# A change to a kernel

A Trainium2 kernel in Tile. Each change is traced through the code before it is run; then its result is given, and at the end why.

## The inputs

From the reference program:

~~~python
D_MODEL = 1024
BATCH = 1
SEQ = 1024
DEPTH = 2
GRID_W = 64
CTX_LEN = 256
N_EVEN = (DEPTH + 1) // 2
N_ODD = DEPTH // 2
D_FF = 4 * D_MODEL
N_MOD = 6
EPS = 1e-6
F32 = jnp.float32
MLA_HEADS = 8
MLA_NOPE = 64
MLA_ROPE = 32
MLA_V = 64
MLA_QK = MLA_NOPE + MLA_ROPE
MLA_Q_RANK = 3 * D_MODEL // 8
MLA_KV_RANK = D_MODEL // 4
ROPE_THETA = 10000.0
Q_BLOCK = 128
GLA_HEADS = 4
GLA_DK = 64
GLA_DV = 128
GLA_GATE_RANK = 16
GLA_GATE_NORM = 16.0
GLA_CHUNK = 64
GDN_HEADS = 8
GDN_DK = 64
GDN_DV = 128
GDN_CONV = 3
GDN_CHUNK = 64
EVEN_SPLITS = (MLA_Q_RANK, MLA_KV_RANK, MLA_ROPE,
               GLA_HEADS * GLA_DK, GLA_HEADS * GLA_DK, GLA_HEADS * GLA_DV, GLA_HEADS * GLA_DV,
               2 * GLA_GATE_RANK)
EVEN_IN = 2240
MIX_WIDTH = MLA_HEADS * MLA_V + GLA_HEADS * GLA_DV
GDN_QKV = 2 * GDN_HEADS * GDN_DK + GDN_HEADS * GDN_DV
ODD_SPLITS = (GDN_QKV, GDN_HEADS * GDN_DV, 2 * GDN_HEADS, 2 * GDN_HEADS)
ODD_IN = 3104
GDN_WIDTH = GDN_HEADS * GDN_DV
def setup_inputs(seed: int = 0) -> dict:
    key = jax.random.key(seed)
    ks = iter(jax.random.split(key, 40))
    nrm = lambda shape, scale: jax.random.normal(next(ks), shape, F32) * scale
    gain = lambda shape: 1.0 + 0.05 * jax.random.normal(next(ks), shape, F32)
    d = D_MODEL
    dt = jnp.exp(jax.random.uniform(next(ks), (N_ODD, 2, GDN_HEADS), F32, np.log(1e-3), np.log(1e-1)))
    return {
        "x": nrm((BATCH, SEQ, d), 1.0),
        "c": nrm((BATCH, d), 1.0),
        "ctx": nrm((BATCH, CTX_LEN, d), 1.0),
        "c_ctx": nrm((d,), 1.0),
        "ada_w": nrm((DEPTH, d, N_MOD * d), 0.5 * d ** -0.5),
        "ada_b": nrm((DEPTH, N_MOD * d), 0.02),
        "norm1_w": gain((DEPTH, d)),
        "norm2_w": gain((DEPTH, d)),
        "mlp_w1": nrm((DEPTH, d, D_FF), d ** -0.5),
        "mlp_w2": nrm((DEPTH, D_FF, d), D_FF ** -0.5),
        "even_w_in": nrm((N_EVEN, d, EVEN_IN), d ** -0.5),
        "mla_q_norm": gain((N_EVEN, MLA_Q_RANK)),
        "mla_w_uq": nrm((N_EVEN, MLA_Q_RANK, MLA_HEADS * MLA_QK), MLA_Q_RANK ** -0.5),
        "mla_kv_norm": gain((N_EVEN, MLA_KV_RANK)),
        "mla_w_ukv": nrm((N_EVEN, MLA_KV_RANK, MLA_HEADS * (MLA_NOPE + MLA_V)), MLA_KV_RANK ** -0.5),
        "gla_gate_up": nrm((N_EVEN, 2, GLA_GATE_RANK, GLA_HEADS * GLA_DK), GLA_GATE_RANK ** -0.5),
        "gla_gate_bias": nrm((N_EVEN, 2, GLA_HEADS * GLA_DK), 0.1),
        "gla_o_norm": gain((N_EVEN, GLA_DV)),
        "even_w_out": nrm((N_EVEN, MIX_WIDTH, d), MIX_WIDTH ** -0.5),
        "gdn_w_in": nrm((N_ODD, d, ODD_IN), d ** -0.5),
        "gdn_conv_w": nrm((N_ODD, GDN_CONV, GDN_QKV), GDN_CONV ** -0.5),
        "gdn_a_log": jnp.log(jax.random.uniform(next(ks), (N_ODD, 2, GDN_HEADS), F32, 1.0, 16.0)),
        "gdn_dt_bias": dt + jnp.log(-jnp.expm1(-dt)),
        "gdn_o_norm": gain((N_ODD, GDN_DV)),
        "gdn_w_out": nrm((N_ODD, GDN_WIDTH, d), GDN_WIDTH ** -0.5),
        "final_norm": gain((d,)),
    }
def setup_inputs(seed=0):
    import zlib
    import numpy as np
    out = dict(_drawn_inputs(seed))
    spreads = {}
    factors = {'ctx': 2.806,
     'c_ctx': 2.895,
     'mla_q_norm': 8.0,
     'mla_w_uq': 3.226,
     'mla_kv_norm': 8.0,
     'gla_gate_bias': 8.0,
     'gla_o_norm': 7.385,
     'gdn_o_norm': 27.253,
     'norm2_w': 3.581}
    for name, (base, spread) in spreads.items():
        noise = np.random.default_rng([zlib.crc32(name.encode()), seed]).standard_normal(out[name].shape)
        drawn = base * np.exp(spread * noise) if base else spread * noise
        out[name] = jnp.asarray(drawn.astype(out[name].dtype))
    for name, factor in factors.items():
        out[name] = (out[name] * factor).astype(out[name].dtype)
    return out
~~~

## The kernel

This version passes the check below. Parts that the changes do not touch are left out, as marked.

~~~python
from contextlib import ExitStack
import numpy as np
import concourse.bass as bass
import concourse.tile as tile
from concourse import mybir
from concourse._compat import with_exitstack
F32 = mybir.dt.float32
F32R = mybir.dt.float32r
I32 = mybir.dt.int32
AF = mybir.ActivationFunctionType
ALU = mybir.AluOpType
AX = mybir.AxisListType
PSUM = bass.MemoryType.PSUM
DRAM = bass.MemoryType.DRAM
D = 1024
KD = D // 128
LAT = 1024
CTX = 256
T = LAT + CTX
NT = T // 128
# ... lines 21 to 24 left out
BLOCKS = [(0, 512), (512, 512), (1024, 256)]
# ... lines 26 to 28 left out
def hybrid_backbone(ctx: ExitStack, tc: tile.TileContext, a, out, taps=None):
    nc = tc.nc
    taps = taps or {}
    V, S, G, PE = nc.vector, nc.scalar, nc.gpsimd, nc.tensor
    def pool(stack, name, bufs=1, **kw):
        return stack.enter_context(tc.tile_pool(name=name, bufs=bufs, reuse_waits="tile", **kw))
# ... lines 35 to 42 left out
    def after(ins, prev):
        if prev is not None:
            tc.add_manual_dep(ins.ins, prev.ins.name,
                              mybir.DependencyInfo(mybir.DependencyClass.NoSync, mybir.DependencyReason.DATA), reason="order")
        return ins
# ... lines 48 to 73 left out
    def lane(gen, weight=1.0, front=False):
        lanes.insert(0 if front else len(lanes), (gen, weight))
        return gen
    cc = const.tile([128, KD, 2], F32, name="cc")
    nc.sync.dma_start(out=cc, in_=a["cc"])
    ident = const.tile([128, 128], F32, name="ident")
    nc.sync.dma_start(out=ident, in_=a["ident"])
# ... lines 81 to 87 left out
    S.activation(out=sc, in_=cc, func=AF.Silu)
# ... lines 89 to 92 left out
    def ada_lane(l, mods, cols, wpool, accpool, ppool, ptag, wait=1):
        nj = cols // 128
        for m in mods:
            for u in range(m * D // cols, (m + 1) * D // cols):
# ... lines 97 to 106 left out
                for _ in range(wait):
                    yield None
                pt = ppool.tile([128, nj, 2], F32, name="adat", tag=ptag)
                for j in range(nj):
                    for c in range(2):
                        PE.matmul(pt[:, j, c:c + 1], acc[c][:, j * 128:(j + 1) * 128], ones, start=True, stop=True)
                us = slice(u * nj, (u + 1) * nj)
                V.tensor_tensor(out=mod[l][:, us, :], in0=pt, in1=adab[:, l, us].unsqueeze(2).to_broadcast([128, nj, 2]), op=ALU.add)
# ... lines 115 to 117 left out
    def ada_first(m, half, wpool, ypool, ppool):
        u = 2 * m + half
        py = ppool.tile([128, 512], F32, name="py", tag="q")
# ... lines 121 to 125 left out
        V.tensor_copy(out=y[:2], in_=py[:2])
        pt = ppool.tile([128, 4, 2], F32, name="adat", tag="q")
        for j in range(4):
            PE.matmul(pt[:, j, :], y[:2, j * 128:(j + 1) * 128], ident[:2, :2], start=True, stop=True)
        us = slice(u * 4, u * 4 + 4)
        V.tensor_tensor(out=mod[0][:, us, :], in0=pt, in1=adab[:, 0, us].unsqueeze(2).to_broadcast([128, 4, 2]), op=ALU.add)
        if m == 1:
            ada_scales(0, 0, slice(4 * half, 4 * half + 4))
    def ada_scales(l, which, ks=slice(0, KD)):
# ... lines 135 to 138 left out
    def split(src, hi, lo, lo_eng, hi_scale=None):
        if hi_scale is None:
            S.copy(out=hi, in_=src)
# ... lines 142 to 144 left out
    def load_w(src, wp, n=1024, wbufs=None, eng=None, sp=None):
        st = (sp or wp).tile([128, n], F32, name="wst", tag="wst", **({"bufs": wbufs} if wbufs else {}))
# ... lines 147 to 151 left out
    def mm3(ps, hi_w, lo_w, hi_x, lo_x, first, last):
        PE.matmul(ps, hi_w, hi_x, start=first, stop=False)
        PE.matmul(ps, hi_w, lo_x, start=False, stop=False)
        PE.matmul(ps, lo_w, hi_x, start=False, stop=last)
# ... lines 156 to 165 left out
    def rsqrt_small(p, ssq, n, dim, gain=1.0):
        m, m2, t, y = (p.tile([128, n], F32, name=x, tag=x) for x in ("rs_m", "rs_m2", "rs_t", "rs_y"))
        s0 = p.tile([128, n], I32, name="rs_s", tag="rs_s")
        g2 = gain * gain
        V.tensor_scalar(out=m, in0=ssq, scalar1=-0.5 / (dim * g2), scalar2=-0.5 * EPS / g2, op0=ALU.mult, op1=ALU.add)
        V.tensor_scalar(out=s0, in0=m.bitcast(I32), scalar1=-0.5, scalar2=1597463007.0 - 2.0 ** 22 - 2.0 ** 30, op0=ALU.mult, op1=ALU.add)
        V.tensor_scalar(out=m2, in0=m, scalar1=3.375, scalar2=None, op0=ALU.mult)
        r = s0.bitcast(F32)
        V.tensor_tensor(out=t, in0=r, in1=r, op=ALU.mult)
        V.tensor_tensor(out=t, in0=t, in1=m, op=ALU.mult)
        V.scalar_tensor_tensor(out=t, in0=t, scalar=5.0 / 3.0, in1=t, op0=ALU.add, op1=ALU.mult)
        V.scalar_tensor_tensor(out=y, in0=t, scalar=1.25, in1=r, op0=ALU.add, op1=ALU.mult)
        V.tensor_tensor(out=t, in0=y, in1=y, op=ALU.mult)
        V.tensor_tensor(out=t, in0=t, in1=m2, op=ALU.mult)
        V.scalar_tensor_tensor(out=y, in0=t, scalar=2.25, in1=y, op0=ALU.add, op1=ALU.mult)
        return y
    def rsqrt_pool(p, ssq, n, dim):
        m, t, u, y = (p.tile([128, n], F32, name=x, tag=x) for x in ("rp_m", "rp_t", "rp_u", "rp_y"))
        s0 = p.tile([128, n], I32, name="rp_s", tag="rp_s")
        G.tensor_scalar(out=m, in0=ssq, scalar1=-0.5 / dim, scalar2=-0.5 * EPS, op0=ALU.mult, op1=ALU.add)
        G.tensor_scalar(out=s0, in0=m.bitcast(I32), scalar1=-0.5, scalar2=1597463007.0 - 2.0 ** 22 - 2.0 ** 30, op0=ALU.mult, op1=ALU.add)
        r = s0.bitcast(F32)
        for _ in range(3):
# ... lines 189 to 194 left out
    def stat_lane(hs, c0, n, tp, small, pp, ptag, dim, inc=False, engs=(V, G)):
        acc = []
        for i, h in enumerate(hs):
            sq = tp.tile([128, 512], F32, name="sq", tag="t")
            S.activation(out=sq[:, :n], in_=h[:, c0:c0 + n], func=AF.Square)
            if len(acc) < (1 if inc else 2) or (inc and i == len(hs) - 1):
                acc.append(sq)
# ... lines 202 to 205 left out
        for _ in range(2 if inc else 1):
# ... lines 207 to 209 left out
        last = None
        for t in range(nt):
            for i, x in enumerate(acc):
                last = after(PE.matmul(st[:, t:t + 1], x[:, t * 128:(t + 1) * 128], ones, start=(i == 0), stop=(i == len(acc) - 1)), last)
        r = rsqrt_small(small, st[:, :nt], nt, dim)
        yield 1.2
        return r
    def spread(r, nt, pp, ptag):
        rb = pp.tile([128, 512], F32, name="rb", tag=ptag)
        for t in range(nt):
            PE.matmul(rb[:, t * 128:(t + 1) * 128], r[:, t:t + 1].to_broadcast([128, 128]), ident, start=True, stop=True)
# ... lines 221 to 224 left out
    def norm_lane(hs, c0, n, A, B, dst, tp, small, pp, ptag, r=None, inc=False, rb=None, ks=range(KD)):
        c = 0 if c0 < LAT else 1
        if r is None and rb is None:
            r = yield from stat_lane(hs, c0, n, tp, small, pp, ptag, D, inc)
# ... lines 229 to 232 left out
        for k in ks:
            hi, lo = dst(k)
            t1 = tp.tile([128, 512], F32, name="nt1", tag="t")
            V.scalar_tensor_tensor(out=t1[:, :n], in0=hs[k][:, c0:c0 + n], scalar=A[:, k, c:c + 1], in1=rb[:, :n],
# ... lines 237 to 245 left out
    class Act:
        def __init__(self):
            self.t = {}
        def add(self, p, nm, blocks):
            for c0, n in blocks:
                self.t[c0] = (n, [p.tile([128, n], F32R, name=f"{nm}h{c0}_{k}") for k in range(KD)],
                              [p.tile([128, n], F32R, name=f"{nm}l{c0}_{k}") for k in range(KD)])
        def at(self, k, c0, n):
# ... lines 254 to 257 left out
    d_gs = [dram.tile([128, T], F32, name=f"d_gs{i}") for i in range(4)]
# ... lines 259 to 263 left out
    d_mix = [dram.tile([128, T], F32, name=f"d_mix{i}") for i in range(KD)]
# ... lines 265 to 267 left out
    keep = pool(e0, "keep", side="right")
    small_t = keep.tile([128, T], F32, name="small_t")
    cq = [keep.tile([128, T], F32, name=f"cq{i}") for i in range(3)]
    ckv = [keep.tile([128, T], F32, name=f"ckv{i}") for i in range(2)]
    ksm = pool(e0, "ksm", side="right")
    lssq = ksm.tile([128, 2, NT], F32, name="lssq")
    mn_w = const.tile([128, 5], F32, name="mn_w")
    nc.sync.dma_start(out=mn_w, in_=a["mla_nw"])
    gst = ExitStack()
    ADAW = 1.3
    gla = {}
    def gla_gates(g):
        for h in range(4):
            while h and ("kn", h - 1) not in gla:
                yield None
            ab = g.sb.tile([128, T], F32, name="gab")
            mn = g.sb.tile([128, T], F32, name="gmn")
            for (c0, n) in BLOCKS:
# ... lines 286 to 296 left out
            for z in range(2):
                p0 = slice(64 * z, 64 * z + 64)
                st = -1 if z else 1
                V.tensor_tensor_scan(out=b[p0, ::st], data0=g.cm[p0], data1=mn[p0, ::st],
                                     initial=0.0, op0=ALU.mult, op1=ALU.add)
                yield 1.4
            E_ = mn
            S.activation(out=E_, in_=b, func=AF.Exp, scale=1.0 / 16.0)
            S.activation(out=b, in_=b, func=AF.Exp, scale=-1.0 / 16.0)
            yield None
            while h and ("out", h - 1) not in gla:
                yield None
# ... lines 309 to 323 stand in the diff
                pt = g.pp.tile([128, 4, 128], F32, name="pt", tag="p")
                for i in range(m):
# ... lines 326 to 332 stand in the diff
        k = g.sb.tile([128, T], F32, name="gk")
        for z in range(2):
            nc.sync.dma_start(out=q[64 * z:64 * z + 64], in_=d_gq[h // 2][r0:r0 + 64, :])
            nc.sync.dma_start(out=k[64 * z:64 * z + 64], in_=d_gk[h // 2][r0:r0 + 64, :])
        v = g.sb.tile([128, NT, 128], F32, name="gvt")
# ... lines 338 to 432 stand in the diff
        g = Gla()
# ... lines 434 to 440 stand in the diff
        nc.sync.dma_start(out=g.gb, in_=a["gb"])
        g.on = gc.tile([128, 1], F32, name="gon")
        nc.sync.dma_start(out=g.on, in_=a["gla_on"])
        g.cm = gc.tile([128, T], F32, name="cm")
        G.memset(g.cm, 1.0)
        G.memset(g.cm[:, 0::64], 0.0)
        g.mk = gc.tile([128, 2, 128], F32, name="mk")
        nc.sync.dma_start(out=g.mk, in_=a["gmask"])
        gla_load(g, 0)
        lane(gla_gates(g), 2.0)
        lane(gla_main(g), 2.0)
    with ExitStack() as e1:
        ap_ = pool(e1, "a0")
# ... lines 454 to 460 stand in the diff
                for w, (_, dst) in zip(ws, chunks):
                    ps = pp.tile([128, 512], F32, name="ps", tag="p")
                    group(ps, n, KD, lambda k: colk(w, k), lambda k: a0.at(k, c0, n), rate, every)
                    dst(c0, n, ps)
                if between:
                    between(b)
        evp = pool(e1, "evd", 2)
        def to_dram(dst, func=None):
            def f(c0, n, ps):
                t = evp.tile([128, 512], F32, name="evt", tag="evt")
                if func is None:
# ... lines 472 to 476 left out
        def to_sb(dst):
            return lambda c0, n, ps: S.copy(out=dst[:, c0:c0 + n], in_=ps[:, :n])
        with ExitStack() as e2:
            xp = pool(e2, "x0")
            tmp = pool(e2, "tmp0", 5)
            small = pool(e2, "sm0", 2)
            xs = [xp.tile([128, T], F32, name=f"x{k}") for k in range(KD)]
            def load_x(b):
                c0, n = BLOCKS[b]
                for k in range(KD):
                    nc.sync.dma_start(out=xs[k][:, c0:c0 + n], in_=a["xT"][k * 128:(k + 1) * 128, c0:c0 + n])
            def norm0(b, **kw):
                c0, n = BLOCKS[b]
                return norm_lane(xs, c0, n, A1[0], mod[0][:, 0:8, :], lambda k: a0.at(k, c0, n), tmp, small, pp, "p", **kw)
            c0, n = BLOCKS[0]
            first = [(0, to_sb(small_t)), (1, to_dram(d_gq[0])), (3, to_dram(d_gk[0]))]
            pq = pool(e2, "ppq", 3, space=PSUM)
# ... lines 494 to 501 left out
            pss = [pp.tile([128, 512], F32, name="ps", tag="p") for _ in range(2)]
            for half in range(2):
# ... lines 504 to 510 left out
                for k in range(4 * half, 4 * half + 4):
                    for w, ps in zip(ws0, pss):
                        mm3(ps[:, :n], *colk(w, k), *a0.at(k, c0, n), k == 0, k == KD - 1)
            e3.close()
            wx = pool(e2, "wx", 1)
            ws0.append(load_w(a["ewT"][3], wx))
            for (_, dst), ps in zip(first, pss):
                dst(c0, n, ps)
            nl = lane(norm0(1, r=r1))
            dense0(first[2:], BLOCKS[:1], 0.8, 1.6, None, ws0[2:])
            complete(nl)
            lane(norm0(2))
            dense0(first, BLOCKS[1:2], 0.8, 1.6, None, ws0)
            drain()
            dense0(first, BLOCKS[2:], 0.8, 1.6, None, ws0)
        with ExitStack() as e2:
            aw = pool(e2, "aw1", 5, side="right")
            ac = pool(e2, "ac1", 2, side="right")
            ada = lane(ada_lane(0, (2, 3, 4), 512, aw, ac, pp, "p", 2), ADAW)
            wn = pool(e2, "wn0", 1)
            def dense_N(dst):
                his, los = [], []
                for q in range(4):
# ... lines 534 to 538 left out
                    his.append(hi)
                    los.append(lo)
                for t in range(NT):
                    ps = pp.tile([128, 512], F32, name="ps", tag="p")
                    for k in range(KD):
                        hx, lx = a0.at(k, t * 128, 128)
# ... lines 545 to 550 left out
            dense0([(2, to_dram(d_gq[1]))], BLOCKS, 0.9)
            dense0([(4, to_dram(d_gk[1]))], BLOCKS, 0.9)
            def gv_out(t, ps):
                v = evp.tile([128, 512], F32, name="evt", tag="evt")
                S.copy(out=v, in_=ps)
# ... lines 556 to 559 left out
        def lat_stat(j, i, c0, n, sq):
            yield None
            t0, nt = c0 // 128, n // 128
# ... lines 563 to 565 left out
            dst = lssq[:, j, t0:t0 + nt]
# ... lines 567 to 571 left out
        def latent_lane(j, hs, w0, dim):
            yield None
            r = rsqrt_small(ksm, lssq[:, j], NT, dim)
            yield 1.5
            yield None
            for (c0, n) in BLOCKS:
                rb = pp.tile([128, 512], F32, name="ps", tag="p")
                for t in range(n // 128):
                    PE.matmul(rb[:, t * 128:(t + 1) * 128], r[:, c0 // 128 + t:c0 // 128 + t + 1].to_broadcast([128, 128]), ident,
                              start=True, stop=True)
                for i, x in enumerate(hs):
# ... lines 583 to 585 left out
        def latent(j, i, hs):
            def f(c0, n, ps):
                S.copy(out=hs[i][:, c0:c0 + n], in_=ps[:, :n])
                sq = evp.tile([128, 512], F32, name="evt", tag="evt")
                S.activation(out=sq[:, :n], in_=ps[:, :n], func=AF.Square)
                lane(lat_stat(j, i, c0, n, sq), front=True)
            dense0([((5, 8)[j] + i, f)], BLOCKS, 0.8, 1.6)
            if i == len(hs) - 1:
                pump(0.1)
                pump(0.1)
                lane(latent_lane(j, hs, (0, 3)[j], (384, 256)[j]))
# ... lines 597 to 609 stand in the diff
                nc.sync.dma_start(out=taps[nm][i], in_=dd[i])
    el = ExitStack()
    hip = pool(el, "hip")
    cqh = [hip.tile([128, T], F32R, name=f"cqh{i}") for i in range(3)]
    ckh = [hip.tile([128, T], F32R, name=f"ckh{i}") for i in range(2)]
    cql = [hip.tile([128, T], F32R, name=f"cql{i}") for i in range(3)]
    ckl = [hip.tile([128, T], F32R, name=f"ckl{i}") for i in range(2)]
    wp = pool(el, "wa", 2)
    def proj(m, nm, kt, xh, xl, w, pp, tag):
        hi, lo = w
        for (c0, n) in BLOCKS:
            ps = pp.tile([128, 512], F32, name="S", tag=tag)
            for k in range(kt):
                mm3(ps[:, :n], hi[:, k * 128:(k + 1) * 128], lo[:, k * 128:(k + 1) * 128],
                    xh[k][:, c0:c0 + n], xl[k][:, c0:c0 + n], k == 0, k == kt - 1)
            yield c0, n, ps[:, :n]
    with ExitStack() as e2:
        rp = pool(e2, "rope")
        cosT = rp.tile([128, LAT], F32, name="cosT")
        sinT = rp.tile([128, LAT], F32, name="sinT")
        nc.scalar.dma_start(out=cosT, in_=a["cosT"])
        nc.scalar.dma_start(out=sinT, in_=a["sinT"])
        tmp = pool(e2, "tmpq", 2)
        pp = pool(e2, "ppq", 5, space=PSUM)
        wv = [load_w(a["ukvv"][:, k * 512:(k + 1) * 512], wp, 512) for k in range(2)]
        for hs, hh, hl in ((ckv, ckh, ckl), (cq, cqh, cql)):
            for (c0, n) in BLOCKS:
                for i, x in enumerate(hs):
                    split(x[:, c0:c0 + n], hh[i][:, c0:c0 + n], hl[i][:, c0:c0 + n], (V, G)[i % 2])
        for (c0, n) in BLOCKS:
            cs = slice(c0, c0 + n)
            kp, k2 = (tmp.tile([32, 512], F32, name=x, bufs=1)[:, :n] for x in ("kp", "k2"))
            if c0 < LAT:
                V.tensor_tensor(out=kp, in0=small_t[0:32, cs], in1=cosT[0:32, cs], op=ALU.mult)
                V.tensor_tensor(out=k2, in0=small_t[32:64, cs], in1=sinT[32:64, cs], op=ALU.mult)
                G.tensor_tensor(out=kp, in0=kp, in1=k2, op=ALU.add)
            else:
                G.tensor_copy(out=kp, in_=small_t[0:32, cs])
            kph, kpl = (tmp.tile([32, 512], F32R, name=x, bufs=1)[:, :n] for x in ("kph", "kpl"))
            split(kp, kph, kpl, G)
            G.dma_start(out=d_kp[0][:, cs], in_=kph)
            G.dma_start(out=d_kp[1][:, cs], in_=kpl)
        for t in range(NT):
            ps = pp.tile([128, 512], F32, name="pv", tag="p")
            x0 = slice(t * 128, (t + 1) * 128)
# ... lines 655 to 660 left out
            S.copy(out=vo, in_=ps)
            nc.sync.dma_start(out=d_v[t * 128:(t + 1) * 128, :], in_=vo)
            pump(1.3)
        for g in range(2):
            wpe = [load_w(a["uq"][4 + g + 2 * i], wp, 384, eng=V) for i in range(2)]
            for (c0, n, p1), (_, _, p2) in zip(*(proj(0, "uq", 3, cqh, cql, w, pp, "p") for w in wpe)):
# ... lines 667 to 674 left out
                else:
                    S.copy(out=pef[:, :n], in_=p1)
# ... lines 677 to 683 left out
    gst.close()
    e0.close()
    ea = ExitStack()
    at = pool(ea, "at", side="right")
    Kh = [at.tile([97, T], F32R, name=f"Kh{i}") for i in range(3)]
    Kl = [at.tile([97, T], F32R, name=f"Kl{i}") for i in range(3)]
    Qh = [[at.tile([97, n], F32R, name=f"Qh{i}_{c0}") for c0, n in BLOCKS] for i in range(3)]
    Ql = [[at.tile([97, n], F32R, name=f"Ql{i}_{c0}") for c0, n in BLOCKS] for i in range(3)]
    Vh = [at.tile([128, NT, 128], F32R, name=f"Vh{i}") for i in range(3)]
    Vl = [at.tile([128, NT, 64], F32R, name=f"Vl{i}") for i in range(3)]
    identr = at.tile([128, 128], F32R, name="identr")
    S.copy(out=identr, in_=ident)
    for i in range(3):
        S.copy(out=Kh[i][96:97, :], in_=ident[96:97, 96:97].to_broadcast([1, T]))
        S.activation(out=Kl[i][96:97, :], in_=ident[96:97, 96:97].to_broadcast([1, T]), func=AF.Copy, scale=0.0)
        for q in Ql[i]:
            S.activation(out=q[96:97, :], in_=ident[96:97, 96:97].to_broadcast([1, q.shape[1]]), func=AF.Copy, scale=0.0)
        V.tensor_copy(out=Vh[i][:, :, 64:128], in_=ones.unsqueeze(1).to_broadcast([128, NT, 64]))
        G.dma_start(out=Kh[i][64:96, :], in_=d_kp[0])
        G.dma_start(out=Kl[i][64:96, :], in_=d_kp[1])
# ... lines 704 to 707 left out
    def stage_pools():
        apool = pool(act1_stack, "actA")
        mix.add(apool, "mx", BLOCKS[:1])
        wm[0] = pool(act1_stack, "wm", 3)
        lp[0] = pool(elp, "lo0", 3)
    def prep0(k, b, eng):
        c0, n = BLOCKS[b]
        x = lp[0].tile([128, 512], F32, name="mx_in")
        nc.sync.dma_start(out=x[:, :n], in_=d_mix[k][:, c0:c0 + n])
        if k < 4:
            r = lp[0].tile([128, 512], F32, name="mx_r", bufs=lp[1])
# ... lines 719 to 721 left out
        split(x[:, :n], *mix.at(k, c0, n), eng)
    with ExitStack() as e2:
        vp = pool(e2, "vp", 1, side="right")
        Pp = pool(e2, "Pp", 6, side="right")
        op_ = pool(e2, "op", 2, side="right")
        small = pool(e2, "sma", 4, side="right")
        ppS = pool(e2, "ppS", 5, space=PSUM)
        ppA = pool(e2, "ppA", 2, space=PSUM)
        ppR = pool(e2, "ppR", 1, space=PSUM)
        def pair_ops(m):
            sl = [(2 * m + i) % 3 for i in range(2)]
            wk, wq = load_w(a["ukvk"][m], wp, 256, eng=G if m else V), load_w(a["uq"][m], wp, 384, eng=G if m else V)
            vf = vp.tile([128, NT, 128], F32, name="vf")
# ... lines 735 to 754 left out
        def max_ops(hd, b):
            c0, n = BLOCKS[b]
            kb = BLOCKS if b < 2 else BLOCKS[2:]
# ... lines 758 to 769 left out
            for qt in range(n // 128):
                PE.matmul(pr[:, qt * 128:(qt + 1) * 128], mr[:, qt:qt + 1].to_broadcast([128, 128]), identr, start=True, stop=True)
            S.activation(out=qh[96:97, :], in_=pr[96:97, :n], func=AF.Copy, scale=-1.0)
            yield
        def pv(st):
            hd, b, j, last, ph, pl = st
            c0, n = BLOCKS[b]
# ... lines 777 to 780 left out
            PE.matmul(o[:, :n], vh[:, j, :], ph[:, :n], start=(j == (0 if b < 2 else NTL)), stop=False, skip_group_check=True)
            PE.matmul(o[0:64, :n], vl[:, j, :], ph[:, :n], start=False, stop=False, skip_group_check=True)
            PE.matmul(o[:, :n], vh[:, j, :], pl[:, :n], start=False, stop=last, skip_group_check=True)
            if last:
                ot = op_.tile([65, 512], F32, name="ot")
                S.copy(out=ot[:, :n], in_=o[0:65, :n])
                r0 = 64 * (hd % 2)
                nc.sync.dma_start(out=d_sum[hd:hd + 1, c0:c0 + n], in_=ot[64:65, :n])
                nc.sync.dma_start(out=d_mix[hd // 2][r0:r0 + 64, c0:c0 + n], in_=ot[0:64, :n])
                if hd % 2:
                    rcps.append(rcp_ops(hd // 2, c0, n))
        def rcp_ops(m, c0, n):
            w = n // 64
            sm = small.tile([128, 8], F32, name="sm")
            for i in range(2):
                nc.sync.dma_start(out=sm[64 * i:64 * i + 64, :w], in_=d_sum[2 * m + i, c0:c0 + n].rearrange("(q w) -> q w", w=w))
            for _ in range(3):
                yield
            sq = small.tile([128, 8], F32, name="sq")
            V.reciprocal(out=sq[:, :w], in_=sm[:, :w])
# ... lines 801 to 805 left out
        for hd in range(8):
            for b in range(3):
                ks = range(NT) if b < 2 else range(NTL, NT)
                steps += [(hd, b, j, j == NT - 1) for j in ks]
# ... lines 810 to 813 left out
        for _ in jobs:
            next(pj, None)
        jobs = []
        for hd, b, j, last in steps:
# ... lines 818 to 821 left out
            c0, n = BLOCKS[b]
            ps = ppS.tile([128, 512], F32, name="S", tag="S")
            ko = slice(j * 128, (j + 1) * 128)
# ... lines 825 to 829 left out
            if j % 2:
                S.copy(out=ph[:, :n], in_=P_[:, :n])
# ... lines 832 to 844 left out
            for x in list(rcps):
                if next(x, 1):
                    rcps.remove(x)
            if (hd, b, j) == (7, 2, NT - 1):
                prep0(3, 0, G)
            for _ in range(2):
                if jobs and next(jobs[0], 1):
                    jobs.pop(0)
            pend.append((hd, b, j, last, ph, pl))
# ... lines 854 to 862 left out
    hp = pool(hp_stack, "hres", side="right")
    h = [hp.tile([128, T], F32, name=f"h{k}") for k in range(KD)]
    def norm_of(l, A, row, act, c0, n, pools, **kw):
        return norm_lane(h, c0, n, A[l], mod[l][:, row:row + 8, :], lambda k: act.at(k, c0, n), *pools, **kw)
    def out_proj(l, wname, passes, mix, prep, base, act, add, stack, wp, w, span, sp=None):
        ws = list(w)
        tp = pool(stack, "to", 5)
        small = pool(stack, "smo", 1)
        pp = pool(stack, "ppo", 3, space=PSUM)
        pn = pool(stack, "ppn", 2, space=PSUM)
        for f in prep[0]:
            f()
        for i, blks in enumerate(passes):
            stats = []
            todo = list(prep[i + 1]) if i + 1 < len(passes) else []
            cs = slice(blks[0][0], blks[-1][0] + blks[-1][1])
# ... lines 879 to 908 left out
    def mlp(l, blocks, tail_blocks, act, lanes_in, tail, wp, then=None):
        groups = [2] * 16 if then else [2] * 14 + [1, 3]
        ntok = blocks[-1][0] + blocks[-1][1]
        with ExitStack() as e1:
# ... lines 913 to 940 left out
            done = 0
            for g, ng in enumerate(groups):
                last = g == len(groups) - 1
# ... lines 944 to 1016 left out
    with ExitStack() as e1:
        pp = pool(e1, "pp1d", 4, space=PSUM)
# ... lines 1019 to 1027 left out
        with ExitStack() as e2:
# ... lines 1029 to 1064 left out
            def qk_lane(y, nt, gain, m, key):
                yield None
                nat = cv.tile([128, NT, 128], F32, name="nat", tag="nat")
                ssq = small.tile([128, NT, 2], F32, name="ssq")
                for t0 in range(0, nt, 4):
                    n = min(4, nt - t0)
                    pt = ptp.tile([128, 4, 128], F32, name="pt", tag="t")
# ... lines 1072 to 1088 left out
                for t0 in range(0, nt, 4):
                    n = min(4, nt - t0)
                    pt = ptp.tile([128, 4, 128], F32, name="pt", tag="t")
# ... lines 1092 to 1096 left out
            def v_lane(y, hh):
                yield None
                vn = cv.tile([128, NT, 128], F32, name="vn", tag="nat")
                for t0 in range(0, NT, 4):
                    n = min(4, NT - t0)
                    pt = ptp.tile([128, 4, 128], F32, name="pt", tag="t")
# ... lines 1103 to 1124 left out
            beta, nbeta, gcum, eg, bek, ge, neg = (gate_tile(x) for x in ("beta", "nbeta", "gcum", "eg", "bek", "ge", "neg"))
# ... lines 1126 to 1128 left out
            for c0 in range(0, NC, 10):
# ... lines 1130 to 1133 left out
                for hp_ in range(2):
                    rr = slice(64 * hp_, 64 * hp_ + 64)
# ... lines 1136 to 1172 left out
            def decay_lane():
                for s, m in enumerate(sets):
# ... lines 1175 to 1177 left out
                    for z in range(2):
# ... lines 1179 to 1185 left out
                        for i in range(2):
                            pG = ptp.tile([128, 8, 64], F32, name="pG", tag="t")
                            PE.matmul(pG, tri[:, 2, :], R[:, 8 * i:8 * i + 8].rearrange("p h f -> p (h f)"), start=True, stop=True)
                            if m < 4:
                                gi = g_[:, 8 * i:8 * i + 8].unsqueeze(2).to_broadcast([128, 8, 64])
                                V.tensor_tensor(out=Nm[:, z, 8 * i:8 * i + 8], in0=pG, in1=gi, op=ALU.subtract)
                            else:
                                gi = g_[:, 2 * i:2 * i + 2].unsqueeze(3).to_broadcast([128, 2, 4, 64])
# ... lines 1194 to 1217 left out
            def inv_lane():
                for m in sets:
# ... lines 1220 to 1222 left out
                    def prod(j, dst):
                        for i in range(2):
                            pk = ptp.tile([128, 8, 64], F32, name="pk", tag="t")
                            for c in range(8):
                                for hp_ in range(2):
                                    rr = slice(64 * hp_, 64 * hp_ + 64)
# ... lines 1229 to 1327 left out
        def window(name, n, i, engs):
            w = wpools[i].tile([128, 4, n, 128], F32, name=name)
            for hp_ in range(2):
                rr, cc_ = slice(64 * hp_, 64 * hp_ + 64), slice(64 - 64 * hp_, 128 - 64 * hp_)
# ... lines 1332 to 1341 left out
        def load_x(n=99):
            while xorder and xfree and n:
# ... lines 1344 to 1346 left out
                cs = slice(4 * w, 4 * w + 4)
                for hp_ in range(2):
                    rr = slice(64 * hp_, 64 * hp_ + 64)
# ... lines 1350 to 1353 left out
        def load_y(m, z, w):
# ... lines 1355 to 1357 left out
            cs = slice(4 * w, 4 * w + 4)
            k = slice(0, 2) if w < 4 else 0
            for hp_ in range(2):
                rr = slice(64 * hp_, 64 * hp_ + 64)
# ... lines 1362 to 1397 left out
    def prep1(m, g, gl, ptp):
        p0 = (512, 0, 256, 768)[g]
# ... lines 1400 to 1403 left out
        pt = ptp.tile([128, 4, 128], F32, name="pt", tag="pt")
# ... lines 1405 to 1418 left out
    with ExitStack() as e1:
# ... lines 1420 to 1425 left out
        xfree.extend(xwindow(1, j, (G, G)) for j in range(2))
# ... lines 1427 to 1429 left out
        def scan_round(items, prev):
            pa = [ps_.tile([128, 3, 128], F32, name="pa", tag="pa") for _ in items]
# ... lines 1432 to 1476 left out
                        V.scalar_tensor_tensor(out=S2, in0=it["S"], scalar=ge[it["s1"]], in1=pS[it["i"]], op0=ALU.mult, op1=ALU.add)
# ... lines 1478 to 1577 left out
def prep(inputs):
# ... lines 1579 to 1594 left out
    cq, ckv, kpe, gq, gk, gv, gg, gl = (w[:, o[i]:o[i + 1]] for i in range(8))
# ... lines 1596 to 1613 left out
    cs = np.repeat(np.cos(ang)[:, :, None, :], 2, 2).reshape(LAT, 32)
# ... lines 1615 to 1627 left out
    sm = np.concatenate([w[:, 3072:3104], np.zeros((D, 96), f)], 1)
# ... lines 1629 to 1651 left out
~~~

## The check

Each version is built for the chip and then run in the instruction-level simulator with its race detector on. The run must end, and the outputs must be finite and agree with the reference within bounds. A version can fail by a data race, a semaphore race, a deadlock, NaN or inf, wrong values, a read of memory that it has not written, or a refusal by the build. The simulator fills memory that was never written with NaN and refuses most reads of bytes that still belong to an earlier tile. Tile gives a tile its slot at its first write; tiles of one tag take their slots in the order in which the code first writes them, while other ready work may be reordered; a deadlock over slots is found when the kernel is built.

## Change 1, to the kernel above

~~~diff
--- before.py
+++ after.py
@@ -309,15 +309,18 @@
             ge = g.sm.tile([128, 20], F32, name="gge")
             V.tensor_copy(out=ge[0:64], in_=E_[0:64, 63::64])
             V.tensor_copy(out=ge[64:128], in_=E_[64:128, 0::64])
+            gi = g.sm.tile([128, 20], F32, name="ggi")
+            V.tensor_copy(out=gi[0:64, 0:4], in_=ge[0:64, 16:20])
+            V.tensor_copy(out=gi[0:64, 4:20], in_=ge[0:64, 0:16])
+            V.tensor_copy(out=gi[64:128], in_=ge[64:128, ::-1])
             q, k, v = gla["load", h]
             V.scalar_tensor_tensor(out=q, in0=q, scalar=0.125, in1=E_, op0=ALU.mult, op1=ALU.mult)
             V.tensor_tensor(out=k, in0=k, in1=b, op=ALU.mult)
+            gla["qk", h] = True
             yield 3.0
             V.tensor_tensor(out=b.rearrange("p (c i) -> p c i", i=64), in0=k.rearrange("p (c i) -> p c i", i=64),
                             in1=ge.unsqueeze(2).to_broadcast([128, 20, 64]), op=ALU.mult)
             yield 1.4
-            while h and ("done", h - 1) not in gla:
-                yield None
             kn = g.sb.tile([128, NT, 128], F32, name="gkn", tag="gkn")
             for t0 in (0, 4, 8):
                 m = min(4, NT - t0)
@@ -326,7 +329,7 @@
                     PE.transpose(pt[:, i, :], b[:, (t0 + i) * 128:(t0 + i + 1) * 128], ident)
                 S.copy(out=kn[:, t0:t0 + m, :], in_=pt[:, :m, :])
                 yield 0.6
-            gla["kn", h] = (ge, kn)
+            gla["kn", h] = (gi, kn)
     def gla_load(g, h):
         r0 = 64 * (h % 2)
         q = g.sb.tile([128, T], F32, name="gq")
@@ -338,95 +341,91 @@
         nc.sync.dma_start(out=v, in_=d_gv[:, h * 128:(h + 1) * 128].rearrange("(t p) d -> p t d", p=128))
         gla["load", h] = (q, k, v)
     def gla_main(g):
-        f_order = list(range(16, 20)) + list(range(16))
-        b_order = list(range(19, 15, -1)) + list(range(15, -1, -1))
+        od = [list(range(16, 20)) + list(range(16)), list(range(19, -1, -1))]
+        step = [[o.index(c) for c in range(20)] for o in od]
         for h in range(4):
+            while ("qk", h) not in gla:
+                yield None
+            qd, ki, v = gla["load", h]
+            A_ = g.sb.tile([128, NT, 128], F32, name="gA")
+            for t0 in (0, 4, 8):
+                m = min(4, NT - t0)
+                tb = g.sb.tile([128, 4, 128], F32, name="gtb", tag="gtb", bufs=3)
+                pa = [g.pp.tile([128, 4, 128], F32, name="pa", tag="p") for _ in range(2)]
+                for i in range(m):
+                    for z in range(2):
+                        tt = slice((t0 + i) * 128, (t0 + i + 1) * 128)
+                        PE.matmul(pa[z][:, i, :], ki[64 * z:64 * z + 64, tt], qd[64 * z:64 * z + 64, tt], start=True, stop=True)
+                for z in range(2):
+                    V.tensor_tensor(out=tb[:, :m] if z else A_[:, t0:t0 + m, :], in0=pa[z][:, :m, :],
+                                    in1=g.mk[:, z:z + 1, :].to_broadcast([128, m, 128]), op=ALU.mult)
+                G.tensor_tensor(out=A_[:, t0:t0 + m, :], in0=A_[:, t0:t0 + m, :], in1=tb[:, :m], op=ALU.add)
+                yield 1.4
             while ("kn", h) not in gla:
                 yield None
-            ge, kn = gla["kn", h]
-            qd, ki, v = gla["load", h]
+            gi, kn = gla["kn", h]
             stt = g.sb.tile([128, 20, 128], F32, name="gst")
-            G.memset(stt[0:64, f_order[0], :], 0.0)
-            G.memset(stt[64:128, b_order[0], :], 0.0)
-            for t0 in (0, 4, 8):
-                m = min(4, NT - t0)
-                for z in range(2):
-                    pk = g.pp.tile([128, 4, 128], F32, name="pk", tag="p")
-                    for i in range(m):
-                        PE.matmul(pk[:, i, :], kn[64 * z:64 * z + 64, t0 + i, :], v[64 * z:64 * z + 64, t0 + i, :], start=True, stop=True)
-                    for p0, od in ((0, f_order), (64, b_order)):
-                        runs = []
-                        for i in range(m):
-                            at = od.index(2 * (t0 + i) + z)
-                            if at < 19:
-                                if runs and od[at + 1] == runs[-1][1][-1] + 2:
-                                    runs[-1][1].append(od[at + 1])
-                                else:
-                                    runs.append((i, [od[at + 1]]))
-                        for i, cs in runs:
-                            S.copy(out=stt[p0:p0 + 64, cs[0]:cs[-1] + 1:2, :], in_=pk[p0:p0 + 64, i:i + len(cs), :])
-                    yield 0.9
-            A_ = g.sb.tile([128, NT, 128], F32, name="gA")
-            def scores(t0):
-                m = min(4, NT - t0)
-                tb = g.sb.tile([128, 4, 128], F32, name="gtb", bufs=2)
-                for z in range(2):
-                    pa = g.pp.tile([128, 4, 128], F32, name="pa", tag="p")
-                    for i in range(m):
-                        tt = slice((t0 + i) * 128, (t0 + i + 1) * 128)
-                        PE.matmul(pa[:, i, :], ki[64 * z:64 * z + 64, tt], qd[64 * z:64 * z + 64, tt], start=True, stop=True)
-                    V.tensor_tensor(out=tb[:, :m] if z else A_[:, t0:t0 + m, :], in0=pa[:, :m, :],
-                                    in1=g.mk[:, z:z + 1, :].to_broadcast([128, m, 128]), op=ALU.mult)
-                G.tensor_tensor(out=A_[:, t0:t0 + m, :], in0=A_[:, t0:t0 + m, :], in1=tb[:, :m], op=ALU.add)
-            yield None
-            for i in range(19):
-                for p0, od in ((0, f_order), (64, b_order)):
-                    c, c2 = od[i], od[i + 1]
-                    if i:
-                        V.scalar_tensor_tensor(out=stt[p0:p0 + 64, c2, :], in0=stt[p0:p0 + 64, c, :], scalar=ge[p0:p0 + 64, c:c + 1],
-                                               in1=stt[p0:p0 + 64, c2, :], op0=ALU.mult, op1=ALU.add)
-                yield 0.4
-                if i % 6 == 3 and i < 16:
-                    scores(4 * (i // 6))
-                    yield 1.1
-            o = kn
+            G.memset(stt[:, 0, :], 0.0)
+            for s0 in (0, 8, 16):
+                pk = [g.pp.tile([128, 4, 128], F32, name="pk", tag="p") for _ in range(2)]
+                n = min(8, 19 - s0)
+                for i in range(n):
+                    for d in range(2):
+                        t, z = divmod(od[d][s0 + i], 2)
+                        PE.matmul(pk[i % 2][64 * d:64 * d + 64, i // 2, :], kn[64 * z:64 * z + 64, t, 64 * d:64 * d + 64],
+                                  v[64 * z:64 * z + 64, t, :], start=True, stop=True, tile_position=(64 * z, 64 * d))
+                for i in range(n):
+                    s = s0 + i
+                    V.scalar_tensor_tensor(out=stt[:, s + 1, :], in0=stt[:, s, :], scalar=gi[:, s:s + 1], in1=pk[i % 2][:, i // 2, :],
+                                           op0=ALU.mult, op1=ALU.add)
+                    if i % 4 == 3:
+                        yield 1.4
+            while h and ("done", h - 1) not in gla:
+                yield None
+            o = g.sb.tile([128, NT, 128], F32, name="go")
             ssq = g.sm.tile([128, NT], F32, name="gssq")
             yield None
-            for t0 in (0, 4, 8):
+            for t0 in (8, 0, 4):
                 m = min(4, NT - t0)
-                po = g.pp.tile([128, 4, 128], F32, name="po", tag="p")
+                po = [g.pp.tile([128, 4, 128], F32, name="po", tag="p") for _ in range(2)]
                 last = None
                 for i in range(m):
-                    t = t0 + i
                     for z in range(2):
-                        c = 2 * t + z
-                        last = after(PE.matmul(po[64 * z:64 * z + 64, i, :], qd[:, c * 64:(c + 1) * 64], stt[:, c, :], start=True,
-                                               stop=False, tile_position=(0, 64 * z), skip_group_check=True), last)
-                    last = after(PE.matmul(po[:, i, :], A_[:, t, :], v[:, t, :], start=False, stop=True, skip_group_check=True), last)
-                S.copy(out=o[:, t0:t0 + m, :], in_=po[:, :m, :])
-                tb = g.sb.tile([128, 4, 128], F32, name="gtb", bufs=2)
+                        for d in range(2):
+                            c, rr = 2 * (t0 + i) + (z ^ d), slice(64 * d, 64 * d + 64)
+                            zz = slice(64 * (z ^ d), 64 * (z ^ d) + 64)
+                            last = after(PE.matmul(po[d][zz, i, :], qd[rr, c * 64:(c + 1) * 64], stt[rr, step[d][c], :], start=True,
+                                                   stop=d == 1, tile_position=(64 * d, zz.start), skip_group_check=True), last)
+                for i in range(m):
+                    last = after(PE.matmul(po[0][:, i, :], A_[:, t0 + i, :], v[:, t0 + i, :], start=False, stop=True, skip_group_check=True), last)
+                S.copy(out=o[:, t0:t0 + m, :], in_=po[1][:, :m, :])
+                V.tensor_tensor(out=o[:, t0:t0 + m, :], in0=po[0][:, :m, :], in1=o[:, t0:t0 + m, :], op=ALU.add)
+                tb = g.sb.tile([128, 4, 128], F32, name="gtb", tag="gtb", bufs=3)
                 G.tensor_tensor(out=tb[:, :m], in0=o[:, t0:t0 + m, :], in1=o[:, t0:t0 + m, :], op=ALU.mult)
                 V.tensor_reduce(out=ssq[:, t0:t0 + m], in_=tb[:, :m], axis=AX.X, op=ALU.add)
                 yield 1.2
             gla["out", h] = True
             if h < 3:
                 gla_load(g, h + 1)
-            r = rsqrt_small(g.sm, ssq, NT, 128)
-            V.tensor_tensor(out=o, in0=o, in1=r.unsqueeze(2).to_broadcast([128, NT, 128]), op=ALU.mult)
-            yield 2.8
+            lane(gla_tail(g, h, o, ssq), 2.0)
+            yield 0.1
+    def gla_tail(g, h, o, ssq):
+        r = rsqrt_small(g.sm, ssq, NT, 128)
+        V.tensor_tensor(out=o, in0=o, in1=r.unsqueeze(2).to_broadcast([128, NT, 128]), op=ALU.mult)
+        yield 2.8
+        yield None
+        while ("gs", h) not in gla:
             yield None
-            while ("gs", h) not in gla:
-                yield None
-            for (c0, n) in BLOCKS:
-                gs = g.sb.tile([128, 512], F32, name="gs", bufs=2)
-                nc.sync.dma_start(out=gs[:, :n], in_=d_gs[h][:, c0:c0 + n])
-                pt = g.pp.tile([128, 512], F32, name="pt", tag="p")
-                for i in range(n // 128):
-                    PE.transpose(pt[:, i * 128:(i + 1) * 128], o[:, c0 // 128 + i, :], ident)
-                V.scalar_tensor_tensor(out=gs[:, :n], in0=pt[:, :n], scalar=g.on, in1=gs[:, :n], op0=ALU.mult, op1=ALU.mult)
-                nc.sync.dma_start(out=d_mix[4 + h][:, c0:c0 + n], in_=gs[:, :n])
-                yield 0.7
-            gla["done", h] = True
+        for (c0, n) in BLOCKS:
+            gs = g.sb.tile([128, 512], F32, name="gs", tag="gtb", bufs=3)
+            nc.sync.dma_start(out=gs[:, :n], in_=d_gs[h][:, c0:c0 + n])
+            pt = g.pp.tile([128, 512], F32, name="pt", tag="p")
+            for i in range(n // 128):
+                PE.transpose(pt[:, i * 128:(i + 1) * 128], o[:, c0 // 128 + i, :], ident)
+            V.scalar_tensor_tensor(out=gs[:, :n], in0=pt[:, :n], scalar=g.on, in1=gs[:, :n], op0=ALU.mult, op1=ALU.mult)
+            nc.sync.dma_start(out=d_mix[4 + h][:, c0:c0 + n], in_=gs[:, :n])
+            yield 0.7
+        gla["done", h] = True
     class Gla:
         pass
     def gla_start():
@@ -434,7 +433,7 @@
         gc = pool(gst, "gc", side="right")
         g.sb = pool(gst, "g1", side="right")
         g.sm = pool(gst, "gsm", 2, side="right")
-        g.pp = pool(gst, "gpp", 3, space=PSUM, side="right")
+        g.pp = pool(gst, "gpp", 4, space=PSUM, side="right")
         g.gu = gc.tile([128, 4, 128], F32, name="gu")
         nc.sync.dma_start(out=g.gu[64:96], in_=a["gu"])
         g.gb = gc.tile([128, 4], F32, name="gb")
@@ -454,7 +453,7 @@
         a0 = Act()
         a0.add(ap_, "a0", BLOCKS)
         wp = pool(e1, "w0", 2)
-        pp = pool(e1, "pp1", 5, space=PSUM)
+        pp = pool(e1, "pp1", 4, space=PSUM)
         def dense0(chunks, blocks, rate=0.6, every=1e9, between=None, ws=None):
             ws = ws or [load_w(a["ewT"][m], wp) for m, _ in chunks]
             for b, (c0, n) in enumerate(blocks):
@@ -597,13 +596,8 @@
         for i in range(4):
             dense0([(10 + i, to_dram(d_gs[i], AF.Silu))], BLOCKS, 0.8, 1.6)
             gla["gs", i] = True
-            if i == 0:
-                latent(1, 0, ckv)
-                latent(1, 1, ckv)
-                latent(0, 0, cq)
-            if i == 1:
-                latent(0, 1, cq)
-                latent(0, 2, cq)
+            for j, c, hs in (((1, 0, ckv),), ((1, 1, ckv),), ((0, 0, cq), (0, 1, cq), (0, 2, cq)), ())[i]:
+                latent(j, c, hs)
     if "gq" in taps:
         for nm, dd in (("gq", d_gq), ("gk", d_gk)):
             for i in range(2):
~~~

### Trace

1. The hunks in order.
 - Gates, first half: adds `gi` [128,20] in `g.sm` (2 slots), copied from `ge`; sets `gla["qk", h]`; drops the wait on `("done", h - 1)` before `kn`.
 - Gates, end: publishes `(gi, kn)` instead of `(ge, kn)`.
 - `gla_main`: new `od`/`step`; scores moved forward into two `pa` banks; `stt` indexed by step, with both directions in one scan; `pk` written with row and column tile positions; new tile `go`; `po` becomes two banks; tail split into `gla_tail`; `gtb` tag gets 3 slots and also holds `gs`.
 - `gla_start`: `gpp` 3 to 4 PSUM slots.
 - `a0` block: `pp1` 5 to 4 PSUM slots.
 - Last hunk: `latent` calls redistributed over the four `d_gs` projections.

2. `gi` by hand. For d=0, order 16..19, 0..15: step 0 needs chunk 16, and `gi[0:64, 0:4]` takes `ge` 16:20; step 4 needs chunk 0, and columns 4:20 take 0:16; step 19 gets chunk 15. For d=1, order 19..0, and `ge[64:128, ::-1]` gives step 0 chunk 19 and step 19 chunk 0. All 128 partitions and 20 columns are written before the scan reads `gi[:, s:s + 1]`. SBUF to SBUF on VectorE, with inputs on matching partitions, is legal.

3. Do the early scores read q and k before they are scaled? `gla["qk", h] = True` follows both VectorE writes in trace order, and `gla_main` spins on it, so the matmuls are traced after the writes and Tile orders them. `gla["load", h]` is set earlier still, for h=0 by `gla_load(g, 0)`.

4. Scores. Bank `pa[0]` takes only rows 0-63 and `pa[1]` only rows 64-127, each matmul filling 128 columns at 128*i. The Trainium skill's PSUM page forbids two row tiles in one bank × quadrant at once; here each row tile has its own bank. For t0=8, m=2 and only `:m` is read. `A_` is written for tiles 0-3, 4-7 and 8-9, all ten.

5. `pk`. With s0 even, `od[0][s]` has parity i%2 and `od[1][s]`, being 19-s, parity 1-i%2. Into `pk[0]`: d=0 comes from row tile 0 to partitions 0-63, d=1 from row tile 64 to partitions 64-127. Into `pk[1]` the two are exchanged. Each bank × quadrant sees one row tile. Start and stop are both set, so nothing accumulates. Loops: s0=0 and 8 give n=8, writing steps 1-8 and 9-16; s0=16 gives n=3, writing 17-19. Slot 0 is zeroed, so all 20 states exist. The scan reads one PSUM input, SBUF otherwise, which is legal.

6. Waits that went away. `kn` h+1 used to wait for "done" because `o = kn`; now `o` is `go`, and the first write of the next `go` stands behind `while h and ("done", h - 1) not in gla`. The remaining `("out", h - 1)` wait in gates precedes the q/k writes, and `kn` of h-1 has been read by then. The `gtb` slots are freed by their own reduce, add or outgoing DMA, none of which waits for a later `gtb` tile. No slot cycle appears.

7. `po`, the written-bits. For t0=0, bank `po[0]` is [128,4,128] fp32, 2048 bytes, one whole bank. The first loop issues for i=0,1,2,3 a `start=True` matmul on partitions 0-63 and one on 64-127. Only after all four does the second loop add `A_ @ v` with `start=False`. Does the start at i=1 touch i=0? The PSUM page says a first matmul clears the bits of the whole 2 KiB bank on the quadrants that it writes. So after i=3 only columns 384-511 have bits set. The `A_ @ v` for i=0,1,2 then meets clear bits and overwrites, dropping the forward inter-chunk term of those tiles. The removed code added `A_ @ v` directly after each tile's starts, and the `after` chain fixes the new order. This gives finite wrong values, if the kernel gets built.

8. `po[1]` sees only starts with `stop=d == 1`, reading complete sums; its copy to `o` and the add of `po[0]` use one PSUM input each. That closes.

9. PSUM space, in banks; every tile of these pools that is printed is one bank (512 fp32 columns = 2 KiB), and there are 8 banks per partition. During the `a0` block: `pp1` 4 + `gpp` 4 = 8, which fits. During the x0 part, `pp1` 4 + `ppq` 3 = 7, which fits without `gpp`; `gpp` joins only when `gla_start` runs, whose call is in a left-out line.

10. Does `gpp` live beyond `e1`? It is entered on `gst`: `g.pp = pool(gst, "gpp", 4, space=PSUM, side="right")`. `gst.close()` is printed after the whole rope block, just before `e0.close()`. Inside that block stands `pp = pool(e2, "ppq", 5, space=PSUM)`, with tag "p" tiles of [128,512] F32. No hunk touches that line. The block also calls `pump(1.3)`, so GLA lanes may still be drawing on `gpp` there.
 Before the change: 3 + 5 = 8 banks, exactly the 16 KiB per partition. After it: 4 + 5 = 9 banks, 18 KiB against 16 KiB. The compensation from 5 to 4 was made in `pp1` alone, and `pp1` is closed by then with `e1`.

11. Could it still fit? `gpp` uses the one tag "p" in every printed allocation, with four slots, and the scores' two `pa` tiles coexist with others of the same tag. A pool's slots are `bufs` per tag, so the reservation is four banks until `gst` closes. `ppq` takes five by `bufs=5`. The left-out lines 677 to 683 come after the opening of `ppq`, so nothing there can release banks in time. The overflow stands.

12. The `latent` tuple: i=0 gives (1,0), i=1 (1,1), i=2 the three `cq`, i=3 empty; each latent still runs once and in order before the rope block reads `cq` and `ckv`.

13. Weighing. Two faults are visible: nine PSUM banks asked for while `gpp` and the second `ppq` are both open, and the overwritten partial sums in `po[0]`. The first is met while the kernel is built, on every schedule; the second would show only in a run. The forecast is a refusal by the build for lack of PSUM space, with wrong values as the outcome if the pools somehow fitted.

Verdict before the run: the build refuses it (chance of passing: 3 in 100).

### Result

The version was refused by the build.

~~~text
ValueError: Not enough space for pool "ppq" with 10 kb per partition, max_allocated=0 in MemoryType.PSUM. There was 4 banks left
  Pool allocated at kernel.py:34
  line 1643, in kernel: hybrid_backbone(tc, args, out)
~~~

## Trying a fix

Step 10 found it: the message's 10 kb are the five banks of the rope block's `ppq`, and its 4 banks left are what `gpp` leaves free. Giving `ppq` four keeps the GLA slots. Step 7's lost sums, hidden behind the refusal, are mended too.

~~~diff
--- before.py
+++ after.py
@@ -397,5 +397,4 @@
                             last = after(PE.matmul(po[d][zz, i, :], qd[rr, c * 64:(c + 1) * 64], stt[rr, step[d][c], :], start=True,
                                                    stop=d == 1, tile_position=(64 * d, zz.start), skip_group_check=True), last)
-                for i in range(m):
                     last = after(PE.matmul(po[0][:, i, :], A_[:, t0 + i, :], v[:, t0 + i, :], start=False, stop=True, skip_group_check=True), last)
                 S.copy(out=o[:, t0:t0 + m, :], in_=po[1][:, :m, :])
@@ -625,5 +624,5 @@
         nc.scalar.dma_start(out=sinT, in_=a["sinT"])
         tmp = pool(e2, "tmpq", 2)
-        pp = pool(e2, "ppq", 5, space=PSUM)
+        pp = pool(e2, "ppq", 4, space=PSUM)
         wv = [load_w(a["ukvv"][:, k * 512:(k + 1) * 512], wp, 512) for k in range(2)]
         for hs, hh, hl in ((ckv, ckh, ckl), (cq, cqh, cql)):
~~~

Four banks of `ppq` and four of `gpp` make eight, so the pool fits. The printed users hold at most two `ppq` tiles at once, in the zipped `proj` calls, so four slots should not deadlock. Each `A_` product now follows its own tile's starts, before the next start clears the bits. The remaining risk is SBUF room for `go`, or a slot wait in left-out lines. Chance of passing: 82 in 100.

The patched version passed the check.

The patch cures the fault: `ppq` now opens beside `gpp`, and the outputs agree with the reference; the patched version was not run on a chip. The `ppq` hunk gives up one slot of lookahead. The other gives up issuing the `A_` products after all starts of a group; no run tested it alone, so the need for it rests on the bit rule.

## Why change 1 failed

The deciding rule is bank capacity: the Trainium skill's PSUM page gives 8 banks of 2 KiB per partition, and a pool keeps its banks until the stack that holds it closes, here at `gst.close()`. Before the change `gpp` had 3 slots, and 3 + 5 fitted exactly. Lowering `pp1` pays only for the `a0` block.

On a chip. The build refuses this version, so no program exists and nothing reaches a chip.

The trace in hindsight. Step 10 decided it, and the refusal bears out step 11: no left-out line releases banks in time.

Step 7's second fault was not run in the failing version, since the build stopped first. By the skill's zero-region rule it stands there, and the patched version does not have it, because each `A_ @ v` is added before the next start in `po[0]`. No run held the `ppq` cure alone, so the runs do not show that fault by itself. The refusal says nothing of step 6's finding of no slot cycle; the patched version's run supports it.

To carry over. When a PSUM pool gains a buffer, add up the banks in every block that is open at any time while that pool is open, not only in the block where another pool was lowered to make room.
